# A change to a kernel

A Trainium2 kernel in Tile for eight cores. Each change is traced through the code before it is run; then its result is given, and at the end why.

## The inputs

From the reference program:

~~~python
D_MODEL = 1024
BATCH = 1
SEQ = 256
DEPTH = 1
HEAD_DIM = 64
FOX_HEADS = 8
NSA_HEADS = 8
NSA_KV_GROUPS = 2
NSA_HPG = NSA_HEADS // NSA_KV_GROUPS
FOX_WIDTH = FOX_HEADS * HEAD_DIM
NSA_WIDTH = NSA_HEADS * HEAD_DIM
NSA_KV_WIDTH = NSA_KV_GROUPS * HEAD_DIM
CMP_BLOCK = 32
CMP_STRIDE = 16
SEL_BLOCK = 64
SEL_TOPN = 16
WINDOW = 512
FOX_Q_BLOCK = 128
NSA_Q_BLOCK = 64
REL_BUCKETS = 32
REL_MAX_DIST = 128
N_EXPERTS = 32
TOP_K = 4
D_EXPERT = D_MODEL
SWIGLU_LIMIT = 7.0
SWIGLU_ALPHA = 1.702
MOE_BLOCK = 256
RMS_EPS = 1e-6
NEG = -1e30
BIG = 1e9
IN_SIZES = (FOX_WIDTH, FOX_WIDTH, FOX_WIDTH, FOX_HEADS, NSA_WIDTH,
            NSA_KV_WIDTH, NSA_KV_WIDTH, NSA_KV_WIDTH, NSA_KV_WIDTH, NSA_KV_WIDTH, NSA_KV_WIDTH,
            3 * NSA_HEADS, D_MODEL, D_MODEL)
IN_WIDTH = sum(IN_SIZES)
kernel_name = "hybrid_fox_nsa_moe_block"
_drawn_inputs = setup_float32
def setup_float32(seed: int = 0) -> dict:
    key = jax.random.key(0)
    ks = jax.random.split(key, 32)
    f32 = jnp.float32
    L, D, E, F = DEPTH, D_MODEL, N_EXPERTS, D_EXPERT
    def nrm(k, shape, s):
        return jax.random.normal(k, shape, f32) * s
    return {
        "x": nrm(ks[0], (BATCH, SEQ, D), 1.0),
        "c": nrm(ks[1], (BATCH, D), 1.0),
        "w_ada": nrm(ks[2], (L, D, 6 * D), 0.5 * D ** -0.5),
        "b_ada": nrm(ks[3], (L, 6 * D), 0.02),
        "g_mix_pre": 1.0 + nrm(ks[4], (L, D), 0.05),
        "g_mix_post": 1.0 + nrm(ks[5], (L, D), 0.05),
        "w_in": nrm(ks[6], (L, D, IN_WIDTH), D ** -0.5),
        "b_forget": jax.random.uniform(ks[7], (L, FOX_HEADS), f32, 3.0, 6.0),
        "pe_k": nrm(ks[8], (L, CMP_BLOCK, HEAD_DIM), 0.5),
        "pe_v": nrm(ks[9], (L, CMP_BLOCK, HEAD_DIM), 0.5),
        "w_cmp_k": nrm(ks[10], (L, CMP_BLOCK * HEAD_DIM, HEAD_DIM), (CMP_BLOCK * HEAD_DIM) ** -0.5),
        "w_cmp_v": nrm(ks[11], (L, CMP_BLOCK * HEAD_DIM, HEAD_DIM), (CMP_BLOCK * HEAD_DIM) ** -0.5),
        "w_fox_proj": nrm(ks[12], (L, FOX_WIDTH, D), FOX_WIDTH ** -0.5),
        "w_nsa_proj": nrm(ks[13], (L, NSA_WIDTH, D), NSA_WIDTH ** -0.5),
        "w_mix_out": nrm(ks[14], (L, D, D), D ** -0.5),
        "rel_bias": nrm(ks[15], (REL_BUCKETS, NSA_HEADS), 0.5),
        "g_ffn_pre": 1.0 + nrm(ks[16], (L, D), 0.05),
        "g_ffn_post": 1.0 + nrm(ks[17], (L, D), 0.05),
        "w_router": nrm(ks[18], (L, D, E), D ** -0.5),
        "b_router": nrm(ks[19], (L, E), 0.01),
        "w_gate": nrm(ks[20], (L, E, D, F), D ** -0.5),
        "b_gate": nrm(ks[21], (L, E, F), 0.01),
        "w_up": nrm(ks[22], (L, E, D, F), D ** -0.5),
        "b_up": nrm(ks[23], (L, E, F), 0.01),
        "w_down": nrm(ks[24], (L, E, F, D), F ** -0.5),
        "b_down": nrm(ks[25], (L, E, D), 0.01),
    }
def setup_float32(seed=0):
    import zlib
    import numpy as np
    out = dict(_drawn_inputs(seed))
    spreads = {}
    factors = {'pe_k': 8.0,
     'g_ffn_post': 4.176,
     'b_router': 3.065,
     'b_gate': 8.0,
     'b_up': 8.0,
     'b_down': 8.0}
    for name, (base, spread) in spreads.items():
        noise = np.random.default_rng([zlib.crc32(name.encode()), seed]).standard_normal(out[name].shape)
        drawn = base * np.exp(spread * noise) if base else spread * noise
        out[name] = __import__('jax').numpy.asarray(drawn.astype(out[name].dtype))
    for name, factor in factors.items():
        out[name] = (out[name] * factor).astype(out[name].dtype)
    return out
def setup_inputs():
    return {k: jnp.asarray(v).astype(jnp.bfloat16) for k, v in setup_float32(0).items()}
~~~

## The kernel

This version passes the check below. Parts that the changes do not touch are left out, as marked.

~~~python
import numpy as np
import ml_dtypes
import concourse.bass as bass
from concourse import mybir
# ... lines 5 to 10 stand in the diff
ALL8 = ("core_a", "core_b", "hbm")
GROUPS = [list(range(8))]
NEG = -1e30
def input_shard_spec():
    return {
        "w_ada": (None, None, ALL8),
        "b_ada": (None, ALL8),
        "b_forget": (None, ALL8),
        "w_fox_proj": (None, None, ALL8),
        "w_nsa_proj": (None, None, ALL8),
        "w_mix_out": (None, None, ALL8),
# ... lines 22 to 25 left out
        "b_gate": (None, ALL8, None),
        "b_up": (None, ALL8, None),
        "b_down": (None, ALL8, None),
    }
def _bf(a):
    return np.ascontiguousarray(np.asarray(a, np.float32).astype(ml_dtypes.bfloat16))
def _bucket(n):
    if n < 16:
        return n
    return min(31, 16 + int(np.log(n / 16.0) / np.log(8.0) * 16))
def _constants():
    i = np.arange(128)
    ident = (i[:, None] == i[None, :]).astype(np.float32)
    upper = (i[:, None] <= i[None, :]).astype(np.float32)
# ... lines 40 to 51 stand in the diff
        d = 255 - j
        if d >= 0:
            oh[_bucket(d), j] = 1.0
        else:
            oh[32, j] = NEG
# ... lines 57 to 65 stand in the diff
    w_in = ins["w_in"]
    cst_d = nc.inline_tensor(_constants(), name="cst_tab")
    oh_d = nc.inline_tensor(_onehot(), name="onehot_tab")
    toe_d = nc.dram_tensor("toeplitz_row", [1, 512], BF)
    keep = tc.alloc_tile_pool(name="keep", bufs=1)
    wring = tc.alloc_tile_pool(name="wring", bufs=5)
    work = tc.alloc_tile_pool(name="work", bufs=1)
    early = tc.alloc_tile_pool(name="early", bufs=1)
# ... lines 74 to 82 stand in the diff
    uo = cst[:, 128:384]
    upper = cst[:, 128:256]
# ... lines 85 to 111 stand in the diff
    wmg = early.tile([128, 8, 256], BF, name="wmg")
    r64 = pid * 64
    g64 = (pid // 4) * 64
# ... lines 115 to 179 stand in the diff
    V.memset(onesf[:], 1.0)
    def rstd_from(ss, o):
        S.activation(o, ss, ACT.Ln, bias=eps[0:o.shape[0], :], scale=1.0 / 1024.0)
# ... lines 183 to 188 stand in the diff
    S.activation(sg[:], psm[:, 0:8], ACT.Exp, scale=-1.0)
    V.tensor_scalar_add(sg[:], sg[:], 1.0)
    V.reciprocal(sg[:], sg[:])
    V.tensor_mul(sg[:], sg[:], psm[:, 0:8])
    chl = work.tile([128, 8, 2], BF, name="chl")
    V.tensor_copy(chl[:, :, 0], sg[:])
    V.tensor_sub(chl[:, :, 1], sg[:], chl[:, :, 0])
    junk = early.tile([128, 2, 1024], BF, name="junk")
    ssx = work.tile([128, 2], F32, name="ssx")
    S.activation(junk[:, 0, :], xt[:, 0, :], ACT.Square, accum_out=ssx[:, 0:1])
    V.scalar_tensor_tensor(junk[:, 1, :], xt[:, 1, :], 1.0, xt[:, 1, :], op0=ALU.mult, op1=ALU.mult, accum_out=ssx[:, 1:2])
# ... lines 200 to 202 left out
    pxt = [bank(4 + j, [128, 4, 256], BF, f"pxt{j}") for j in range(2)]
    for a in range(2):
        for k in range(8):
            T.transpose(pxt[k // 4][:, k % 4, 128 * a:128 * a + 128], xt[:, a, 128 * k:128 * k + 128], ident)
    prs = bank(2, [128, 256], F32, "prs")
    for a in range(2):
        T.matmul(prs[:, 128 * a:128 * a + 128], onesf[:], dg[:, a, :], start=True, stop=True)
    rsb = work.tile([128, 256], F32, name="rsb")
    rstd_from(prs[:], rsb[:])
    xnT = early.tile([128, 8, 256], F32, name="xnT")
    for j in range(2):
        V.tensor_mul(xnT[:, 4 * j:4 * j + 4, :], pxt[j][:], rsb[:].unsqueeze(1).to_broadcast([128, 4, 256]))
# ... lines 215 to 233 stand in the diff
        n = cc.remote_dma_broadcast_einops(ada[:], adao[:], remote_sem=rs, repeat="R p f -> S p R f")
        cc.wait_inc(rs, n, acquire=[ada[:]])
    adaf = ada[:].rearrange("p r f -> p (r f)")
    bm = work.tile([128, 2, 256], BF, name="bm")
    for a in range(2):
        src = toe_d[0, :]
        src = bass.AP(src.tensor, src.offset + 128 - 128 * a, [[1, 128], [1, 128 * (a + 1)]])
# ... lines 241 to 257 stand in the diff
    p2 = bank(4, [128, 2, 256], F32, "p2")
    for a in range(2):
        for k in range(8):
            T.matmul(pn[:, a, 0:196], hT[:, k, 128 * a:128 * a + 128], wn[:, k, :], start=(k == 0), stop=(k == 7))
    z = work.tile([128, 2], F32, name="z")
    V.tensor_scalar_add(z[:], pn[:, :, 192], bfg[:, 0:1])
    az = work.tile([128, 2], F32, name="az")
    V.scalar_tensor_tensor(az[:], z[:], -1.0, z[:], op0=ALU.mult, op1=ALU.max)
    S.activation(az[:], az[:], ACT.Exp, scale=-1.0)
    S.activation(az[:], az[:], ACT.Ln, bias=1.0)
    gts = work.tile([128, 2, 3], F32, name="gts")
    S.activation(gts[:], pn[:, :, 193:196], ACT.Exp, scale=-1.0)
    V.tensor_copy(vn[:, :, :, 0:64], pn[:, :, 0:192].rearrange("p a (m d) -> p a m d", m=3))
# ... lines 271 to 277 left out
    V.tensor_copy(nlb[:], nlh[:].rearrange("p a b -> p (a b)").unsqueeze(2).to_broadcast([128, 4, 128]))
    for k in range(8):
        T.matmul(p1[:, 0, :], wq[:, k, 0:128], hT[:, k, :], start=(k == 0), stop=(k == 7))
    S.mul(qT[:], p1[:, 0, :], 0.125)
    for k in range(8):
        T.matmul(p1[:, 1, :], wq[:, k, 128:256], hT[:, k, :], start=(k == 0), stop=(k == 7))
    V.tensor_copy(kT[:], p1[:, 1, :])
    for k in range(8):
        T.matmul(p2[64:128, 1, :], wq[:, k, 384:448], hT[:, k, :], start=(k == 0), stop=(k == 7))
    V.tensor_copy(wT[64:128, :], p2[64:128, 1, :])
    for k in range(8):
        T.matmul(p2[:, 0, :], wq[:, k, 256:384], hT[:, k, :], start=(k == 0), stop=(k == 7))
    S.copy(cT[:], p2[:, 0, :])
    gt = work.tile([128, 2, 4], F32, name="gt")
    V.memset(gt[:, :, 0:1], 1.0)
    V.tensor_scalar_add(gts[:], gts[:], 1.0)
    V.reciprocal(gt[:, :, 1:3], gts[:, :, 1:3])
    V.reciprocal(gt[:, :, 3:4], gts[:, :, 0:1])
    V.memset(gt[0:31, 0, 3:4], 0.0)
    COL = [slice(0, 128), slice(128, 384)]
    lg = [bank(m, [128, 384], F32, f"lg{m}") for m in range(3)]
    for m, kk in ((1, kT), (2, wT)):
        for b in range(2):
            q = qT[64:128, 128 * b:128 * b + 128]
            n = 128 * (b + 1)
            c0 = COL[b].start
            T.matmul(lg[m][:, c0:c0 + n], q, kk[64:128, 0:n], start=True, stop=False)
            T.matmul(lg[m][:, c0:c0 + n], flip, bm[:, b, 0:n], start=False, stop=True)
    for b in range(2):
        q = qT[0:64, 128 * b:128 * b + 128]
        L = lg[0]
        n = 128 * (b + 1)
        c0 = COL[b].start
        T.matmul(L[:, c0:c0 + n], q, kT[0:64, 0:n], start=True, stop=False)
        T.matmul(L[:, c0 + n - 128:c0 + n], ident, cmask, start=False, stop=False)
        for hl in range(2):
            T.matmul(L[:, c0:c0 + n], nlb[:, 2 * hl, :], uo[:, 0:n], start=False, stop=(hl == 1 and b == 0))
            if b == 1:
                T.matmul(L[:, c0 + 128:c0 + 256], nlb[:, 2 * hl + 1, :], upper, start=False, stop=(hl == 1))
# ... lines 317 to 376 stand in the diff
        for b in range(2):
            o = po[b][:, m, 0:65]
            T.matmul(o, pT[m][:, 128 * b:128 * b + 128], vn[:, 0, m, :], start=True, stop=(b == 0))
            if b:
                T.matmul(o, pT[m][:, 256:384], vn[:, 1, m, :], start=False, stop=True)
# ... lines 382 to 401 stand in the diff
        cc.wait_inc(rs, n, acquire=[oall[:]])
    mgs = work.tile([128, 2, 256], F32, name="mgs")
    S.activation(mgs[:], pmg[:], ACT.Exp, scale=-1.0)
    V.tensor_scalar_add(mgs[:], mgs[:], 1.0)
    V.reciprocal(mgs[:], mgs[:])
    pyf = [bank(3, [128, 256], F32, "pyf"), bank(2, [128, 256], F32, "pyn")]
    for s in range(2):
# ... lines 409 to 419 stand in the diff
        cc.wait_inc(rs, n, acquire=[mall[:]])
    xoT = keep.tile([128, 8, 32], F32, name="xoT")
    pxo = bank(4, [128, 8, 32], BF, "pxo")
    for k in range(8):
        T.transpose(pxo[:, k, :], xo[:, 128 * k:128 * k + 128], ident[0:32, 0:32])
    V.tensor_copy(xoT[:], pxo[:])
    pcol2 = bank(5, [128, 64], BF, "pcol2")
    T.transpose(pcol2[:], rows2[:], ident[0:64, 0:64])
    bgu = keep.tile([128, 64], F32, name="bgu")
# ... lines 429 to 431 left out
    V.tensor_mul(gg1[:], adaf[:, 16:24], cols[:, 8:16])
    a2 = work.tile([128, 8], F32, name="a2")
    V.scalar_tensor_tensor(a2[:], adaf[:, 32:40], 1.0, cols[:, 16:24], op0=ALU.add, op1=ALU.mult)
    gg2 = work.tile([128, 8], F32, name="gg2")
    V.tensor_mul(gg2[:], adaf[:, 40:48], cols[:, 24:32])
    wrf = work.tile([128, 8, 32], F32, name="wrf")
    V.tensor_copy(wrf[:], wrt[:])
    self32 = work.tile([8, 128], F32, name="self32")
    V.tensor_copy(self32[:], selq[0:8, :])
    blkf = keep.tile([128, 128], F32, name="blkf")
    V.tensor_copy(blkf[:], blk)
    pg = bank(7, [8, 128], F32, "pg")
# ... lines 444 to 446 left out
    pg2 = bank(7, [128, 128], F32, "pg2")
    T.matmul(pg2[:], self32[:], g2r[:], start=True, stop=True)
    gg2n = keep.tile([128, 128], F32, name="gg2n")
    V.tensor_copy(gg2n[:], pg2[:])
    pmx = bank(0, [128, 256], F32, "pmx")
    for k in range(8):
        T.matmul(pmx[:], wmx[:, k, :], mall[:, k, :], start=(k == 0), stop=(k == 7))
# ... lines 454 to 460 left out
    def bc_tok(t):
        return t.unsqueeze(2).to_broadcast([128, 8, 32])
    def bc_chunk(t):
        return t.unsqueeze(1).to_broadcast([128, 8, 32])
    sq = work.tile([128, 8, 32], BF, name="sq")
    pss = bank(1, [128, 32], F32, "pss")
    rs1 = work.tile([128, 32], F32, name="rs1")
    x2 = keep.tile([128, 8, 32], F32, name="x2")
    S.activation(sq[:], mo[:], ACT.Square)
    for k in range(8):
        T.matmul(pss[:], ones, sq[:, k, :], start=(k == 0), stop=(k == 7))
# ... lines 472 to 476 left out
    pss2 = bank(2, [128, 32], F32, "pss2")
# ... lines 478 to 480 left out
    for k in range(8):
        T.matmul(pss2[:], ones, sq2[:, k, :], start=(k == 0), stop=(k == 7))
# ... lines 483 to 487 left out
    S.copy(h2b[:], h2[:].rearrange("p q (a i) -> p a i q", a=2))
    plr = bank(5, [32, 32], F32, "plr")
    for k in range(8):
        T.matmul(plr[:], h2[:, k, :], wrf[:, k, :], start=(k == 0), stop=False)
    T.matmul(plr[:], ones[0:1, 0:32], brt[:], start=False, stop=True)
    ph = bank(6, [128, 2, 128], BF, "ph")
    for a in range(2):
        T.transpose(ph[:, a, :], h2b[:, a].rearrange("p i q -> p (i q)"), ident)
# ... lines 496 to 502 left out
    S.activation(er[:], lr[:], ACT.Exp, bias=nm0[:])
    h2n = work.tile([128, 2, 128], BF, name="h2n")
    S.copy(h2n[:], ph[:])
    em = work.tile([32, 32], F32, name="em")
    es = work.tile([32, 1], F32, name="es")
    V.scalar_tensor_tensor(em[:], lr[:], mx8[:, 3:4], er[:], op0=ALU.is_ge, op1=ALU.mult, accum_out=es[:])
# ... lines 509 to 511 left out
    h2all = keep.tile([128, 2, 1024], BF, name="h2all")
    wall = keep.tile([128, 2, 32], F32, name="wall")
    with tc.collective(replica_groups=GROUPS, shared_outs=[h2all[:], wall[:]], sems=2) as cc:
        s1, s2 = cc.sems
        n2 = cc.remote_dma_broadcast_einops(wall[:], wr[:], remote_sem=s2, repeat="R (a i) e -> S (R i) a e", sizes={"a": 2})
        n1 = 0
        for a in range(2):
            n1 += cc.remote_dma_broadcast_einops(h2all[:, a, :], h2n[:, a, :], remote_sem=s1, repeat="R (i q) d -> S (R i) (q d)", sizes={"q": 8})
        cc.wait_inc(s2, n2, acquire=[wall[:]])
        cc.wait_inc(s1, n1, acquire=[h2all[:]])
    pe2 = bank(4, [128, 2, 128], F32, "pe2")
# ... lines 523 to 526 left out
    x2n = keep.tile([128, 2, 128], F32, name="x2n")
    V.tensor_copy(x2n[:], pe2[:])
    ps.release()
    early.release()
    work.release()
    late = tc.alloc_tile_pool(name="late", bufs=1, reuse_waits="tile")
    wring2 = tc.alloc_tile_pool(name="wring2", bufs=2, reuse_waits="tile")
    for i in range(5, 7):
        load_expert(i, wring2)
    for i in range(7, 12):
        load_expert(i, wring)
    pm = tc.alloc_tile_pool(name="psM", bufs=1, space=bass.MemoryType.PSUM)
# ... lines 539 to 552 stand in the diff
    V.tensor_scalar(sl[:], w4[:], 0.0, None, op0=ALU.is_gt)
    prk = mbank(0, [128, 2, 4], F32, "prk")
    T.matmul(prk[:, 0, :], ustrict, sl[:, 0, :], start=True, stop=True)
    T.matmul(prk[:, 1, :], ones, sl[:, 0, :], start=True, stop=False)
    T.matmul(prk[:, 1, :], ustrict, sl[:, 1, :], start=False, stop=True)
# ... lines 558 to 595 stand in the diff
    wsl = late.tile([128, 2, 4], F32, name="wsl")
    w4t = late.tile([4, 2, 128], BF, name="w4t")
    PT = late.tile([128, 2, 4, 256], BF, name="PT")
    xgb = [late.tile([128, 8, 256], BF, name=f"xg{j}") for j in range(2)]
    def gather(e):
        xg = xgb[e % 2]
        for kk in range(4):
            px = mbank(kk % 2, [128, 2, 256], F32, "pgx")
# ... lines 604 to 615 stand in the diff
            for bl in range(2):
                first = True
                for a in range(2):
                    for hl in range(2):
# ... lines 620 to 626 stand in the diff
        V.tensor_copy(w4t[:], pwt[:])
    def transposes(e):
        ppt = mbank(6 + e % 2, [128, 2, 256], BF, "ppt")
        for bl in range(2):
            for a in range(2):
                T.transpose(ppt[:, bl, 128 * a:128 * a + 128], P[:, a, e, 128 * bl:128 * bl + 128], ident)
        V.tensor_copy(PT[:, :, e, :], ppt[:])
    def gate_up(e):
# ... lines 635 to 642 stand in the diff
            gs, us, th = gub[fp % 2]
            for w, p in ((wg, pgt), (wu, put)):
                for ff in range(2):
                    f = 2 * fp + ff
                    for k in range(8):
                        T.matmul(p[:, ff, :].shape_from_register(s1["T"]), w[:, k, 128 * f:128 * f + 128],
                                 xg[:, k, :].shape_from_register(s1["T"]), start=(k == 0), stop=(k == 7))
            for ff in range(2):
                f = 8 * e + 2 * fp + ff
                V.tensor_scalar(gs[:, ff, :].shape_from_register(s1["V"]), pgt[:, ff, :].shape_from_register(s1["V"]),
# ... lines 653 to 662 stand in the diff
        py = [mbank(4 + hf, [128, 512], F32, "pyd") for hf in range(2)]
        for k in range(8):
            for hf in range(2):
                T.matmul(py[hf][:], at[:, k, 0:128], wd[:, k, 512 * hf:512 * hf + 512], start=(k == 0), stop=(k == 7))
        S.activation(ys[:, e, 0, 0:512], py[0][:], ACT.Copy, scale=wsl[:, 0, e:e + 1])
        V.tensor_scalar_mul(ys[:, e, 0, 512:1024], py[1][:], wsl[:, 0, e:e + 1])
# ... lines 669 to 695 stand in the diff
    for a in range(2):
        for hf in range(2):
            pc_ = mbank(2 * a + hf, [128, 512], F32, f"pc_{a}{hf}")
            pq[a, hf] = pc_
# ... lines 700 to 706 stand in the diff
    down(3)
    down_past128(3)
    acc = late.tile([128, 2, 1024], BF, name="acc")
# ... lines 710 to 716 stand in the diff
            (V.tensor_copy if hf else S.copy)(acc[:, a, 512 * hf:512 * hf + 512], pc_[:])
    yr = late.tile([128, 2, 128], F32, name="yr")
    yrb = late.tile([128, 2, 128], BF, name="yrb")
    with tc.collective(replica_groups=GROUPS, shared_outs=[yrb[:]], shared_ins=[acc[:]], sems=1) as cc:
        (rs,) = cc.sems
        n = 0
        for a in range(2):
            n += cc.remote_dma_broadcast_einops(yrb[:, a, :], acc[:, a, :], remote_sem=rs, reduce="R (S i) (q d) -> S (i q) d", op=ALU.add, sizes={"q": 8})
        cc.wait_inc(rs, n, acquire=[yrb[:]], acquire_for_writing=[acc[:]])
    sy = late.tile([128, 2], F32, name="sy")
# ... lines 727 to 730 left out
    ry = late.tile([128, 2], F32, name="ry")
    rstd_from(psy[:], ry[:])
    for a in range(2):
        V.scalar_tensor_tensor(yr[:, a, :], yrb[:, a, :], ry[:, a:a + 1], gg2n[:], op0=ALU.mult, op1=ALU.mult)
    fo = late.tile([128, 2, 128], BF, name="fo")
    V.tensor_add(fo[:], yr[:], x2n[:])
    fall = late.tile([128, 2, 1024], BF, name="fall")
# ... lines 738 to 743 left out
    for a in range(2):
        dst = out[0, :, :].rearrange("(r a i) d -> a r i d", r=8, a=2)[a]
        for r in range(8):
            (SY if r % 2 else S).dma_start(out=dst[r], in_=fall[16 * r:16 * r + 16, a, :])
    pm.release()
    wring2.release()
    late.release()
    wring.release()
    keep.release()
~~~

## The check

Each version is built for the chip and then run in the instruction-level simulator with its race detector on. The run must end, and the outputs must be finite and agree with the reference within bounds. A version can fail by a data race, a semaphore race, a deadlock, NaN or inf, wrong values, a read of memory that it has not written, or a refusal by the build. The simulator fills memory that was never written with NaN and refuses most reads of bytes that still belong to an earlier tile. Tile gives a tile its slot at its first write; tiles of one tag take their slots in the order in which the code first writes them, while other ready work may be reordered; a deadlock over slots is found when the kernel is built. The race detector takes semaphore waits and drains, with what follows from them, as order. Queue order serves between TensorE's matmuls and transposes, except in the row-tile case below; on another engine it does not order a compute instruction's write after an earlier compute instruction's read, whatever the distance. It also counts as data races, when nothing orders them, two engines on one PSUM bank and 32-partition quadrant, reads included; two matmuls from different row tiles of one tiling mode into one bank and quadrant; and two Pool instructions in which different Q7 cores both read or both write the same 16 partitions, the cores being counted from each operand's start partition. A wait on an engine's compute instruction covers its earlier compute instructions. Most reads of SBUF or PSUM bytes last written under another tensor's name are refused, padding included.

## Change 1, to the kernel above

~~~diff
--- before.py
+++ after.py
@@ -5,6 +5,7 @@
 BF = mybir.dt.bfloat16
 F32 = mybir.dt.float32
 I32 = mybir.dt.int32
+F16 = mybir.dt.float16
 ACT = mybir.ActivationFunctionType
 ALU = mybir.AluOpType
 AX = mybir.AxisListType
@@ -40,12 +41,12 @@
     ustrict = (i[:, None] < i[None, :]).astype(np.float32)
     ones = np.ones((128, 128), np.float32)
     cmask = np.where(i[None, :] <= i[:, None], 0.0, NEG).astype(np.float32)
-    iota = np.broadcast_to(i[None, :], (128, 128)).astype(np.float32)
+    iota = np.broadcast_to(np.arange(256)[None, :], (128, 256)).astype(np.float32)
     blk = (i[:, None] // 8 == i[None, :] // 8).astype(np.float32)
     sel = np.zeros((128, 128), np.float32)
     for q in range(8):
         sel[q, q::8] = 1.0
-    return _bf(np.concatenate([ident, upper, ones, ustrict, cmask, iota, blk, sel, ident[::-1]], axis=1))
+    return _bf(np.concatenate([ident, upper, ones, ustrict, cmask, blk, sel, ident[::-1], iota], axis=1))
 def _onehot():
     oh = np.zeros((33, 511), np.float32)
     for j in range(511):
@@ -57,9 +58,9 @@
     return _bf(oh)
 def kernel(tc, ins, outs):
     nc = tc.nc
-    ET = mybir.EngineType
-    with tc.manual_schedule(engines={ET.PE, ET.Activation, ET.DVE, ET.SP, ET.Pool}):
+    with tc.manual_schedule(engines={ET.PE, ET.Activation, ET.DVE, ET.SP}):
         _kernel(tc, nc, ins, outs)
+ET = mybir.EngineType
 def _kernel(tc, nc, ins, outs):
     out = outs[0]
     V, S, G, T, SY = nc.vector, nc.scalar, nc.gpsimd, nc.tensor, nc.sync
@@ -74,9 +75,22 @@
     ps = tc.alloc_tile_pool(name="ps", bufs=1, space=bass.MemoryType.PSUM)
     def bank(i, shape, dt, name):
         return ps.tile(shape, dt, name=name, tag=f"b{i}")
+    flight = []
+    def sp_load(o, i, cost):
+        d = SY.dma_start(out=o, in_=i)
+        flight.append((d, cost))
+        tot = 0.0
+        for p, c in reversed(flight):
+            tot += c
+            if tot > 4.2 and p is not d:
+                tc.add_manual_dep(
+                    d.ins, p.ins.name,
+                    mybir.DependencyInfo(mybir.DependencyClass.Sync, mybir.DependencyReason.DATA),
+                    reason="bounded queue")
+                break
     crow = early.tile([8, 128], BF, name="crow")
-    SY.dma_start(out=crow[:], in_=ins["c"][0, :].rearrange("(c p) -> c p", p=128))
-    cst = keep.tile([128, 1152], BF, name="cst")
+    sp_load(crow[:], ins["c"][0, :].rearrange("(c p) -> c p", p=128), 0.1)
+    cst = keep.tile([128, 1280], BF, name="cst")
     S.dma_start(out=cst[:, 0:128], in_=cst_d[:, 0:128])
     S.preload_act_table_set("natural_log_exp_and_others")
     ident = cst[:, 0:128]
@@ -85,27 +99,31 @@
     ones = cst[:, 256:384]
     ustrict = cst[:, 384:512]
     cmask = cst[:, 512:640]
-    iota = cst[:, 640:768]
-    blk = cst[:, 768:896]
-    selq = cst[:, 896:1024]
-    flip = cst[:, 1024:1152]
+    blk = cst[:, 640:768]
+    selq = cst[:, 768:896]
+    flip = cst[:, 896:1024]
+    iota = cst[:, 1024:1280]
     xt = early.tile([128, 2, 1024], BF, name="xt")
     for a in range(2):
-        SY.dma_start(out=xt[:, a, :], in_=ins["x"][0, 128 * a:128 * a + 128, :])
+        sp_load(xt[:, a, :], ins["x"][0, 128 * a:128 * a + 128, :], 0.8)
     wada = early.tile([128, 8, 768], BF, name="wada")
     for h in range(4):
-        SY.dma_start(
-            out=wada[:, 2 * h:2 * h + 2, :],
-            in_=ins["w_ada"][0, 256 * h:256 * h + 256, :].rearrange("(c p) f -> p c f", p=128))
+        sp_load(wada[:, 2 * h:2 * h + 2, :],
+                ins["w_ada"][0, 256 * h:256 * h + 256, :].rearrange("(c p) f -> p c f", p=128), 1.2)
     rows1 = early.tile([38, 128], BF, name="rows1")
+    G.dma_start(out=rows1[32:38, :], in_=ins["b_ada"][0, :].rearrange("(c p) -> c p", p=128))
     for k, nm in enumerate(("g_mix_pre", "g_mix_post", "g_ffn_pre", "g_ffn_post")):
         G.dma_start(out=rows1[8 * k:8 * k + 8, :], in_=ins[nm][0, :].rearrange("(c p) -> c p", p=128))
-    G.dma_start(out=rows1[32:38, :], in_=ins["b_ada"][0, :].rearrange("(c p) -> c p", p=128))
     oh = early.tile([33, 511], BF, name="oh")
     S.dma_start(out=oh[:], in_=oh_d[:, :])
     rb = early.tile([33, 1], BF, name="rb")
     V.memset(rb[:], 1.0)
     S.dma_start(out=rb[0:32, :], in_=ins["rel_bias"][:, :])
+    bfg = early.tile([128, 1], BF, name="bfg")
+    G.dma_start(out=bfg[:], in_=ins["b_forget"][:, :].to_broadcast([128, 1]))
+    pe = early.tile([32, 128], BF, name="pe")
+    G.dma_start(out=pe[:, 0:64], in_=ins["pe_k"][0, :, :])
+    G.dma_start(out=pe[:, 64:128], in_=ins["pe_v"][0, :, :])
     pid = nc.partition_id()
     wq = early.tile([128, 8, 448], BF, name="wq")
     wn = early.tile([128, 8, 196], BF, name="wn")
@@ -115,65 +133,56 @@
     def wcol(off, n):
         return w_in[0, :, bass.ds(off, n)].rearrange("(c p) f -> p c f", p=128)
     with nc.allow_non_contiguous_dma(reason="one column"):
-        SY.dma_start(out=wn[:, :, 192:193], in_=wcol(pid + 1536, 1))
-    SY.dma_start(out=wn[:, :, 193:196], in_=wcol(pid * 3 + 2824, 3))
-    SY.dma_start(out=wn[:, :, 0:64], in_=wcol(r64 + 1024, 64))
-    SY.dma_start(out=wn[:, :, 64:128], in_=wcol(g64 + 2440, 64))
-    SY.dma_start(out=wn[:, :, 128:192], in_=wcol(g64 + 2696, 64))
-    SY.dma_start(out=wq[:, :, 0:64], in_=wcol(r64, 64))
-    SY.dma_start(out=wq[:, :, 64:128], in_=wcol(r64 + 1544, 64))
-    SY.dma_start(out=wq[:, :, 128:192], in_=wcol(r64 + 512, 64))
-    SY.dma_start(out=wq[:, :, 192:256], in_=wcol(g64 + 2312, 64))
-    SY.dma_start(out=wq[:, :, 384:448], in_=wcol(g64 + 2568, 64))
-    SY.dma_start(out=wq[:, :, 256:320], in_=wcol(g64 + 2056, 64))
-    SY.dma_start(out=wq[:, :, 320:384], in_=wcol(g64 + 2184, 64))
-    S.dma_start(out=cst[:, 128:1152], in_=cst_d[:, 128:1152])
-    bfg = early.tile([128, 1], BF, name="bfg")
-    S.dma_start(out=bfg[:], in_=ins["b_forget"][:, :].to_broadcast([128, 1]))
-    pe = early.tile([32, 128], BF, name="pe")
-    S.dma_start(out=pe[:, 0:64], in_=ins["pe_k"][0, :, :])
-    S.dma_start(out=pe[:, 64:128], in_=ins["pe_v"][0, :, :])
+        sp_load(wn[:, :, 192:193], wcol(pid + 1536, 1), 0.45)
+    sp_load(wn[:, :, 193:196], wcol(pid * 3 + 2824, 3), 0.45)
+    sp_load(wn[:, :, 0:64], wcol(r64 + 1024, 64), 0.73)
+    sp_load(wn[:, :, 64:128], wcol(g64 + 2440, 64), 0.73)
+    sp_load(wn[:, :, 128:192], wcol(g64 + 2696, 64), 0.73)
+    sp_load(wq[:, :, 0:64], wcol(r64, 64), 0.73)
+    sp_load(wq[:, :, 64:128], wcol(r64 + 1544, 64), 0.73)
+    sp_load(wq[:, :, 128:192], wcol(r64 + 512, 64), 0.73)
+    sp_load(wq[:, :, 192:256], wcol(g64 + 2312, 64), 0.73)
+    sp_load(wq[:, :, 384:448], wcol(g64 + 2568, 64), 0.73)
+    sp_load(wq[:, :, 256:320], wcol(g64 + 2056, 64), 0.73)
+    sp_load(wq[:, :, 320:384], wcol(g64 + 2184, 64), 0.73)
+    sp_load(cst[:, 128:1280], cst_d[:, 128:1280], 0.9)
     wc = early.tile([128, 32, 128], BF, name="wc")
     G.memset(wc[0:64, :, 0:64], 0.0)
     G.memset(wc[64:128, :, 64:128], 0.0)
-    SY.dma_start(out=wc[0:64, :, 64:128], in_=ins["w_cmp_k"][0, :, :].rearrange("(j d) e -> d j e", d=64))
-    SY.dma_start(out=wc[64:128, :, 0:64], in_=ins["w_cmp_v"][0, :, :].rearrange("(j d) e -> d j e", d=64))
-    SY.dma_start(out=wmg[:, :, 0:128], in_=wcol(pid * 128 + 2848, 128))
-    SY.dma_start(out=wmg[:, :, 128:256], in_=wcol(pid * 128 + 3872, 128))
+    sp_load(wc[0:64, :, 64:128], ins["w_cmp_k"][0, :, :].rearrange("(j d) e -> d j e", d=64), 1.46)
+    sp_load(wc[64:128, :, 0:64], ins["w_cmp_v"][0, :, :].rearrange("(j d) e -> d j e", d=64), 1.46)
+    sp_load(wmg[:, :, 0:128], wcol(pid * 128 + 2848, 128), 1.46)
+    sp_load(wmg[:, :, 128:256], wcol(pid * 128 + 3872, 128), 1.46)
     wfn = early.tile([128, 8, 128], BF, name="wfn")
-    SY.dma_start(out=wfn[0:64], in_=ins["w_fox_proj"][0, :, :].rearrange("(h d) f -> d h f", d=64))
-    SY.dma_start(out=wfn[64:128], in_=ins["w_nsa_proj"][0, :, :].rearrange("(h d) f -> d h f", d=64))
+    sp_load(wfn[0:64], ins["w_fox_proj"][0, :, :].rearrange("(h d) f -> d h f", d=64), 0.73)
+    sp_load(wfn[64:128], ins["w_nsa_proj"][0, :, :].rearrange("(h d) f -> d h f", d=64), 0.73)
     wmx = early.tile([128, 8, 128], BF, name="wmx")
-    SY.dma_start(out=wmx[:], in_=ins["w_mix_out"][0, :, :].rearrange("(c p) f -> p c f", p=128))
+    sp_load(wmx[:], ins["w_mix_out"][0, :, :].rearrange("(c p) f -> p c f", p=128), 1.46)
     xo = early.tile([32, 1024], BF, name="xo")
-    SY.dma_start(out=xo[:], in_=ins["x"][0, bass.ds(pid * 32, 32), :])
+    sp_load(xo[:], ins["x"][0, bass.ds(pid * 32, 32), :], 0.2)
     wrt = early.tile([128, 8, 32], BF, name="wrt")
-    SY.dma_start(out=wrt[:], in_=ins["w_router"][0, :, :].rearrange("(c p) e -> p c e", p=128))
+    sp_load(wrt[:], ins["w_router"][0, :, :].rearrange("(c p) e -> p c e", p=128), 0.45)
     brt = early.tile([1, 32], BF, name="brt")
-    SY.dma_start(out=brt[:], in_=ins["b_router"][:, :])
+    sp_load(brt[:], ins["b_router"][:, :], 0.1)
     rows2 = early.tile([64, 128], BF, name="rows2")
-    SY.dma_start(out=rows2[0:32, :], in_=ins["b_gate"][0, :, :].rearrange("e (c p) -> (e c) p", p=128))
-    SY.dma_start(out=rows2[32:64, :], in_=ins["b_up"][0, :, :].rearrange("e (c p) -> (e c) p", p=128))
+    sp_load(rows2[0:32, :], ins["b_gate"][0, :, :].rearrange("e (c p) -> (e c) p", p=128), 0.1)
+    sp_load(rows2[32:64, :], ins["b_up"][0, :, :].rearrange("e (c p) -> (e c) p", p=128), 0.1)
     bdn = keep.tile([4, 1024], BF, name="bdn")
-    SY.dma_start(out=bdn[:], in_=ins["b_down"][0, :, :])
+    sp_load(bdn[:], ins["b_down"][0, :, :], 0.1)
     wexp = []
     worder = [(e, nm) for e in range(4) for nm in ("w_gate", "w_up", "w_down")]
-    pieces = []
-    DEPTH = 5
     def load_expert(i, pool):
         e, nm = worder[i]
         w = pool.tile([128, 8, 1024], BF, name="wexp", tag="wexp")
         for k in range(8):
-            d = SY.dma_start(out=w[:, k, :], in_=ins[nm][0, e, 128 * k:128 * k + 128, :])
-            if len(pieces) >= DEPTH:
-                tc.add_manual_dep(
-                    d.ins, pieces[-DEPTH].ins.name,
-                    mybir.DependencyInfo(mybir.DependencyClass.Sync, mybir.DependencyReason.DATA),
-                    reason="bounded queue")
-            pieces.append(d)
+            sp_load(w[:, k, :], ins[nm][0, e, 128 * k:128 * k + 128, :], 0.8)
         wexp.append(w)
     for i in range(5):
         load_expert(i, wring)
+    gub = [[keep.tile([128, 2, 256], BF, name=f"gub{j}_{v}") for v in range(3)] for j in range(2)]
+    for j in range(2):
+        for v in range(3):
+            V.memset(gub[j][v][:], 0.0)
     eps = keep.tile([128, 1], F32, name="eps")
     V.memset(eps[:], 1e-6)
     onesf = work.tile([128, 128], F32, name="onesf")
@@ -183,6 +192,8 @@
         S.activation(o, o, ACT.Exp, scale=-0.5)
     identf = keep.tile([128, 128], F32, name="identf")
     V.tensor_copy(identf[:], ident)
+    identh = work.tile([128, 128], F16, name="identh")
+    V.tensor_copy(identh[:], ident)
     psm = bank(0, [128, 160], BF, "psm")
     T.transpose(psm[:, 0:8], crow[:], ident[0:8, 0:8])
     sg = work.tile([128, 8], F32, name="sg")
@@ -215,19 +226,19 @@
     T.transpose(psm[:, 8:46], rows1[:], ident[0:38, 0:38])
     cols = keep.tile([128, 38], F32, name="cols")
     V.tensor_copy(cols[:], psm[:, 8:46])
+    pada = bank(1, [128, 6, 2], F32, "pada")
+    for k in range(8):
+        for m in range(6):
+            T.matmul(pada[:, m, :], wada[:, k, 128 * m:128 * m + 128], chl[:, k, :], start=(k == 0 and m == 0), stop=(k == 7), skip_group_check=True)
+    adao = work.tile([128, 6], F32, name="adao")
+    V.tensor_add(adao[:], pada[:, :, 0], cols[:, 32:38])
+    V.tensor_add(adao[:], adao[:], pada[:, :, 1])
     ptz = bank(3, [1, 511], F32, "ptz")
     T.matmul(ptz[:], rb[:], oh[:], start=True, stop=True)
     tzr = work.tile([1, 512], BF, name="tzr")
     V.memset(tzr[:], 0.0)
     V.tensor_copy(tzr[:, 0:511], ptz[:])
     G.dma_start(out=toe_d[:, :], in_=tzr[:])
-    pada = bank(1, [128, 6, 2], F32, "pada")
-    for k in range(8):
-        for m in range(6):
-            T.matmul(pada[:, m, :], wada[:, k, 128 * m:128 * m + 128], chl[:, k, :], start=(k == 0 and m == 0), stop=(k == 7), skip_group_check=True)
-    adao = work.tile([128, 6], F32, name="adao")
-    V.tensor_add(adao[:], pada[:, :, 0], cols[:, 32:38])
-    V.tensor_add(adao[:], adao[:], pada[:, :, 1])
     ada = keep.tile([128, 8, 6], F32, name="ada")
     with tc.collective(replica_groups=GROUPS, shared_outs=[ada[:]], sems=1) as cc:
         (rs,) = cc.sems
@@ -241,17 +252,17 @@
         G.dma_start(out=bm[:, a, 0:128 * (a + 1)], in_=src)
     a1 = work.tile([128, 8], F32, name="a1")
     V.scalar_tensor_tensor(a1[:], adaf[:, 8:16], 1.0, cols[:, 0:8], op0=ALU.add, op1=ALU.mult)
-    hT = early.tile([128, 8, 256], BF, name="hT")
+    hT = early.tile([128, 8, 256], F16, name="hT")
     for k in range(8):
         if k % 2 == 0:
             V.tensor_scalar(hT[:, k, :], xnT[:, k, :], a1[:, k:k + 1], adaf[:, k:k + 1], op0=ALU.mult, op1=ALU.add)
         else:
             S.activation(hT[:, k, :], xnT[:, k, :], ACT.Identity, scale=a1[:, k:k + 1], bias=adaf[:, k:k + 1])
-    qT = work.tile([128, 256], BF, name="qT")
-    kT = work.tile([128, 256], BF, name="kT")
-    cT = work.tile([128, 256], BF, name="cT")
-    wT = work.tile([128, 256], BF, name="wT")
-    vn = work.tile([128, 2, 3, 65], BF, name="vn")
+    qT = work.tile([128, 256], F16, name="qT")
+    kT = work.tile([128, 256], F16, name="kT")
+    cT = work.tile([128, 256], F16, name="cT")
+    wT = work.tile([128, 256], F16, name="wT")
+    vn = work.tile([128, 2, 3, 65], F16, name="vn")
     V.memset(vn[:, :, :, 64:65], 1.0)
     pn = bank(6, [128, 2, 256], F32, "pn")
     p1 = bank(7, [128, 2, 256], F32, "p1")
@@ -317,60 +328,57 @@
     ppe = bank(5, [128, 32], BF, "ppe")
     T.transpose(ppe[:], pe[:], ident[0:32, 0:32])
     pet = work.tile([128, 32], BF, name="pet")
-    S.copy(pet[:], ppe[:])
+    V.tensor_copy(pet[:], ppe[:])
     pc = bank(3, [128, 32], F32, "pc")
     for j in range(32):
-        T.matmul(pc[:, 16:17], wc[:, j, :], pet[:, j:j + 1], start=(j == 0), stop=(j == 31))
-    pec = work.tile([128, 1], F32, name="pec")
-    S.copy(pec[:], pc[:, 16:17])
-    pcc = bank(5, [128, 16], F32, "pcc")
+        T.matmul(pc[:, 0:15], wc[:, j, :], cT[:, j:j + 225:16], start=(j == 0), stop=(j == 31))
+    pcp = bank(5, [128, 1], F32, "pcp")
     for j in range(32):
-        T.matmul(pcc[:, 0:15], wc[:, j, :], cT[:, j:j + 225:16], start=(j == 0), stop=(j == 31))
+        T.matmul(pcp[:], wc[:, j, :], pet[:, j:j + 1], start=(j == 0), stop=(j == 31))
     nmx = work.tile([128, 2, 4], F32, name="nmx")
-    pb = [work.tile([128, 384], BF, name=f"pb{m}") for m in range(3)]
-    def softmax(m, b):
-        V.tensor_reduce(nmx[:, b, m:m + 1], lg[m][:, COL[b]], AX.X, ALU.max, negate=True)
-        S.activation(pb[m][:, COL[b]], lg[m][:, COL[b]], ACT.Exp, bias=nmx[:, b, m:m + 1])
-    for b in range(2):
-        softmax(1, b)
-    ckv = work.tile([128, 16], BF, name="ckv")
-    V.tensor_scalar_add(ckv[:, 0:15], pcc[:, 0:15], pec[:, 0:1])
-    pvc = bank(4, [16, 64], BF, "pvc")
-    T.transpose(pvc[0:15, :], ckv[0:64, 0:15], ident[0:64, 0:64])
-    vc = work.tile([16, 65], BF, name="vc")
-    V.memset(vc[:, 64:65], 1.0)
+    pb = [work.tile([128, 384], F16, name=f"pb{m}") for m in range(3)]
     bmc = work.tile([128, 16], BF, name="bmc")
     V.memset(bmc[:], NEG)
     V.tensor_copy(bmc[:, 0:7], bm[:, 0, 31:128:16])
-    for b in range(2):
-        softmax(2, b)
+    for m in (1, 2, 0):
+        for b in range(2):
+            V.tensor_reduce(nmx[:, b, m:m + 1], lg[m][:, COL[b]], AX.X, ALU.max, negate=True)
+        for b in range(2):
+            S.activation(pb[m][:, COL[b]], lg[m][:, COL[b]], ACT.Exp, bias=nmx[:, b, m:m + 1])
+    pec = work.tile([128, 1], F32, name="pec")
+    V.tensor_copy(pec[:], pcp[:])
+    ckv = work.tile([128, 16], F16, name="ckv")
+    V.tensor_scalar_add(ckv[:, 0:15], pc[:, 0:15], pec[:, 0:1])
+    pvc = bank(4, [16, 64], F16, "pvc")
+    T.transpose(pvc[0:15, :], ckv[0:64, 0:15], identh[0:64, 0:64])
+    vc = work.tile([16, 65], F16, name="vc")
+    V.memset(vc[:, 64:65], 1.0)
     V.tensor_copy(vc[0:15, 0:64], pvc[0:15, :])
-    for b in range(2):
-        softmax(0, b)
     lc = bank(3, [128, 2, 16], F32, "lc")
     for b in range(2):
         q = qT[64:128, 128 * b:128 * b + 128]
         T.matmul(lc[:, b, 0:15], q, ckv[64:128, 0:15], start=True, stop=False)
         T.matmul(lc[:, b, 0:15], flip, bm[:, 1, 31:256:16] if b else bmc[:, 0:15], start=False, stop=True)
-    pcb = work.tile([128, 2, 16], BF, name="pcb")
+    pcb = work.tile([128, 2, 16], F16, name="pcb")
     for b in range(2):
         V.tensor_reduce(nmx[:, b, 3:4], lc[:, b, 0:15], AX.X, ALU.max, negate=True)
+    for b in range(2):
         S.activation(pcb[:, b, 0:15], lc[:, b, 0:15], ACT.Exp, bias=nmx[:, b, 3:4])
     pmg = bank(6, [128, 2, 256], F32, "pmg")
     for s in range(2):
         for k in range(8):
             T.matmul(pmg[:, s, :], wmg[:, k, 128 * s:128 * s + 128], hT[:, k, :], start=(k == 0), stop=(k == 7))
-    ppA = bank(4, [128, 2, 384], BF, "ppA")
-    ppB = bank(5, [128, 2, 384], BF, "ppB")
+    ppA = bank(4, [128, 2, 384], F16, "ppA")
+    ppB = bank(5, [128, 2, 384], F16, "ppB")
     dstp = {1: ppA[:, 0, :], 2: ppA[:, 1, :], 0: ppB[:, 0, :]}
-    pT = [work.tile([128, 384], BF, name=f"pT{m}") for m in range(3)]
+    pT = [work.tile([128, 384], F16, name=f"pT{m}") for m in range(3)]
     for m in (1, 2, 0):
         for j in range(3):
-            T.transpose(dstp[m][:, 128 * j:128 * j + 128], pb[m][:, 128 * j:128 * j + 128], ident)
-        V.tensor_copy(pT[m][:], dstp[m])
-    for b in range(2):
-        T.transpose(ppB[0:15, 1, 128 * b:128 * b + 128], pcb[:, b, 0:15], ident)
-    pcT = work.tile([16, 256], BF, name="pcT")
+            T.transpose(dstp[m][:, 128 * j:128 * j + 128], pb[m][:, 128 * j:128 * j + 128], identh[:])
+        (S.copy if m == 2 else V.tensor_copy)(pT[m][:], dstp[m])
+    for b in range(2):
+        T.transpose(ppB[0:15, 1, 128 * b:128 * b + 128], pcb[:, b, 0:15], identh[:])
+    pcT = work.tile([16, 256], F16, name="pcT")
     S.copy(pcT[0:15, :], ppB[0:15, 1, 0:256])
     po = [bank(1 + b, [128, 4, 66], F32, f"po{b}") for b in range(2)]
     for m in (1, 2, 0):
@@ -382,20 +390,25 @@
     for b in range(2):
         T.matmul(po[b][:, 3, 0:65], pcT[0:15, 128 * b:128 * b + 128], vc[0:15, :], start=True, stop=True)
     rg = work.tile([128, 2, 4], F32, name="rg")
-    on = work.tile([128, 2, 128], BF, name="on")
+    on = work.tile([128, 2, 128], F16, name="on")
     ot = work.tile([128, 2, 64], F32, name="ot")
-    pot = bank(0, [128, 2, 128], BF, "pot")
+    pot = bank(0, [128, 2, 128], F16, "pot")
     for b in range(2):
         V.reciprocal(rg[:, b, :], po[b][:, :, 64])
-        V.tensor_mul(rg[:, b, :], rg[:, b, :], gt[:, b, :])
+    V.tensor_mul(rg[:], rg[:], gt[:])
+    for b in range(2):
         S.activation(on[:, b, 0:64], po[b][:, 0, 0:64], ACT.Copy, scale=rg[:, b, 0:1])
+    for b in range(2):
         V.tensor_scalar_mul(ot[:, b, :], po[b][:, 1, 0:64], rg[:, b, 1:2])
+    for b in range(2):
         V.scalar_tensor_tensor(ot[:, b, :], po[b][:, 2, 0:64], rg[:, b, 2:3], ot[:, b, :], op0=ALU.mult, op1=ALU.add)
+    for b in range(2):
         V.scalar_tensor_tensor(on[:, b, 64:128], po[b][:, 3, 0:64], rg[:, b, 3:4], ot[:, b, :], op0=ALU.mult, op1=ALU.add)
-        T.transpose(pot[:, b, :], on[:, b, :], ident)
-    ob = work.tile([128, 256], BF, name="ob")
+    for b in range(2):
+        T.transpose(pot[:, b, :], on[:, b, :], identh[:])
+    ob = work.tile([128, 256], F16, name="ob")
     V.tensor_copy(ob[:], pot[:].rearrange("p b q -> p (b q)"))
-    oall = work.tile([128, 8, 256], BF, name="oall")
+    oall = work.tile([128, 8, 256], F16, name="oall")
     with tc.collective(replica_groups=GROUPS, shared_outs=[oall[:]], sems=1) as cc:
         (rs,) = cc.sems
         n = cc.remote_dma_broadcast_einops(oall[:], ob[:], remote_sem=rs, repeat="R p f -> S p R f")
@@ -409,11 +422,11 @@
         for h in range(8):
             T.matmul(pyf[s][:], wfn[64 * s:64 * s + 64, h, :], oall[64 * s:64 * s + 64, h, :], start=(h == 0), stop=(h == 7))
     m1 = work.tile([128, 2, 256], F32, name="m1")
-    mb = work.tile([128, 256], BF, name="mb")
+    mb = work.tile([128, 256], F16, name="mb")
     for s in range(2):
         V.tensor_mul(m1[:, s, :], pyf[s][:], mgs[:, s, :])
     V.tensor_add(mb[:], m1[:, 0, :], m1[:, 1, :])
-    mall = work.tile([128, 8, 256], BF, name="mall")
+    mall = work.tile([128, 8, 256], F16, name="mall")
     with tc.collective(replica_groups=GROUPS, shared_outs=[mall[:]], sems=1) as cc:
         (rs,) = cc.sems
         n = cc.remote_dma_broadcast_einops(mall[:], mb[:], remote_sem=rs, repeat="R p f -> S p R f")
@@ -539,14 +552,8 @@
     def mbank(i, shape, dt, name):
         return pm.tile(shape, dt, name=name, tag=f"m{i}")
     actT = [late.tile([128, 8, 256], BF, name=f"actT{j}") for j in range(2)]
-    gub = [[late.tile([128, 2, 256], BF, name=f"gub{j}_{v}") for v in range(3)] for j in range(2)]
     ys = late.tile([128, 4, 2, 1024], BF, name="ys")
-    for j in range(2):
-        V.memset(actT[j][:], 0.0)
-        for v in range(3):
-            V.memset(gub[j][v][:], 0.0)
-    G.memset(ys[:, :, 1, :], 0.0)
-    S.preload_act_table(ACT.Tanh)
+    S.preload_act_table(ACT.Sigmoid)
     w4 = late.tile([128, 2, 4], F32, name="w4")
     V.tensor_copy(w4[:], wall[:, :, bass.ds(pid * 4, 4)])
     sl = late.tile([128, 2, 4], BF, name="sl")
@@ -558,38 +565,32 @@
     pcn = mbank(1, [128, 4], F32, "pcn")
     for a in range(2):
         T.matmul(pcn[:], ones, sl[:, a, :], start=(a == 0), stop=(a == 1))
-    cnt = late.tile([1, 8], I32, name="cnt")
-    cnf = late.tile([1, 8], F32, name="cnf")
-    V.tensor_scalar_max(cnf[:, 0:4], pcn[0:1, :], 1.0)
-    V.tensor_scalar(cnf[:, 4:8], cnf[:, 0:4], 128.5, 511.0, op0=ALU.is_gt, op1=ALU.mult)
-    V.tensor_scalar_add(cnf[:, 4:8], cnf[:, 4:8], 1.0)
-    V.tensor_copy(cnt[:], cnf[:])
+    cnt = late.tile([1, 4], I32, name="cnt")
+    V.tensor_scalar_max(cnt[:], pcn[0:1, :], 1.0)
     rk = late.tile([128, 2, 4], F32, name="rk")
     V.scalar_tensor_tensor(rk[:], prk[:], 1.0, sl[:], op0=ALU.add, op1=ALU.mult)
     V.tensor_scalar_add(rk[:], rk[:], -1.0)
-    iota2 = late.tile([128, 256], F32, name="iota2")
-    V.tensor_copy(iota2[:, 0:128], iota)
-    V.tensor_scalar_add(iota2[:, 128:256], iota, 128.0)
     P = late.tile([128, 2, 4, 256], BF, name="P")
+    def onehot(e):
+        for a in range(2):
+            V.tensor_scalar(P[:, a, e, :], iota, rk[:, a, e:e + 1], None, op0=ALU.is_equal)
+    _, nreg = nc.values_load_multi_w_load_instructions(
+        cnt[0:1, 0:4], engines=[ET.PE, ET.DVE, ET.Activation], min_val=1, max_val=256, skip_runtime_bounds_check_because="a count of 256 tokens, at least one")
+    onehot(0)
     shp = {}
-    for eng, key in ((T, "T"), (V, "V"), (S, "S")):
-        for e in range(4):
-            nreg = eng.value_load(cnt[0:1, e:e + 1], min_val=1, max_val=256)
-            r1 = eng.shape_register(2 * e)
-            shp[key, e, 1] = r1
-            eng.move_shape([r1], [[(1, nreg)]])
+    def shapes(e):
+        for eng, key in ((T, "T"), (V, "V"), (S, "S")):
+            r = [eng.shape_register(3 * e + j) for j in range(3)]
+            past = ((nreg[e] - 1) // 128) * 511 + 1
             if key == "T":
-                oreg = eng.value_load(cnt[0:1, 4 + e:5 + e], min_val=1, max_val=512)
-                r2 = eng.shape_register(2 * e + 1)
-                eng.move_shape([r2], [[(1, oreg)]])
-                shp[key, e, 2] = r2
+                eng.move_shape([r[0], r[2]], [[(1, nreg[e])], [(1, past)]])
+            elif key == "V":
+                eng.move_shape([r[0], r[1], r[2]], [[(1, nreg[e])], [(1, nreg[e]), (256, 2)], [(1, past)]])
             else:
-                r2 = eng.shape_register(2 * e + 1)
-                eng.move_shape([r2], [[(256, 2), (1, nreg)]])
-                shp[key, e, 2] = r2
-    for e in range(4):
-        for a in range(2):
-            V.tensor_scalar(P[:, a, e, :], iota2[:], rk[:, a, e:e + 1], None, op0=ALU.is_equal)
+                eng.move_shape([r[0], r[1]], [[(1, nreg[e])], [(1, nreg[e]), (256, 2)]])
+            shp[key, e] = r
+    shapes(0)
+    onehot(1)
     w4b = late.tile([128, 2, 2, 4], BF, name="w4b")
     V.tensor_copy(w4b[:, 0], w4[:])
     V.tensor_sub(w4b[:, 1], w4[:], w4b[:, 0])
@@ -604,12 +605,12 @@
             for k2 in range(2):
                 k = 2 * kk + k2
                 for a in range(2):
-                    T.matmul(px[:, k2, :].shape_from_register(shp["T", e, 1]), h2all[:, a, 128 * k:128 * k + 128],
-                             P[:, a, e, :].shape_from_register(shp["T", e, 1]), start=(a == 0), stop=(a == 1))
+                    T.matmul(px[:, k2, :].shape_from_register(shp["T", e][0]), h2all[:, a, 128 * k:128 * k + 128],
+                             P[:, a, e, :].shape_from_register(shp["T", e][0]), start=(a == 0), stop=(a == 1))
             if kk % 2:
-                V.tensor_copy(xg[:, 2 * kk:2 * kk + 2, :].shape_from_register(shp["V", e, 2]), px[:].shape_from_register(shp["V", e, 2]))
+                V.tensor_copy(xg[:, 2 * kk:2 * kk + 2, :].shape_from_register(shp["V", e][1]), px[:].shape_from_register(shp["V", e][1]))
             else:
-                S.activation(xg[:, 2 * kk:2 * kk + 2, :].shape_from_register(shp["S", e, 2]), px[:].shape_from_register(shp["S", e, 2]), ACT.Copy)
+                S.activation(xg[:, 2 * kk:2 * kk + 2, :].shape_from_register(shp["S", e][1]), px[:].shape_from_register(shp["S", e][1]), ACT.Copy)
     def slots():
         pws = mbank(6, [128, 2, 4], F32, "pws")
         for e in range(4):
@@ -620,7 +621,7 @@
                         T.matmul(pws[:, bl, e:e + 1], P[:, a, e, 128 * bl:128 * bl + 128], w4b[:, hl, a, e:e + 1],
                                  start=first, stop=(a == 1 and hl == 1))
                         first = False
-        V.tensor_scalar_mul(wsl[:], pws[:], 0.5)
+        V.tensor_copy(wsl[:], pws[:])
         pwt = mbank(7, [4, 2, 128], F32, "pwt")
         for a in range(2):
             T.transpose(pwt[:, a, :], w4[:, a, :], identf[:])
@@ -635,8 +636,8 @@
         wg, wu = wexp[3 * e:3 * e + 2]
         xg = xgb[e % 2]
         at = actT[e % 2]
-        s1 = {k: shp[k, e, 1] for k in "TVS"}
-        s2 = {k: shp[k, e, 2] for k in "VS"}
+        s1 = {k: shp[k, e][0] for k in "TVS"}
+        s2 = {k: shp[k, e][1] for k in "VS"}
         for fp in range(4):
             pgt = mbank(fp % 2, [128, 2, 256], F32, "pgt")
             put = mbank(2 + fp % 2, [128, 2, 256], F32, "put")
@@ -653,10 +654,10 @@
                                 bgu[:, f:f + 1], 7.0, op0=ALU.add, op1=ALU.min)
                 S.activation(us[:, ff, :].shape_from_register(s1["S"]), put[:, ff, :].shape_from_register(s1["S"]),
                              ACT.Identity, bias=bgu[:, 32 + f:33 + f])
-            S.activation(th[:].shape_from_register(s2["S"]), gs[:].shape_from_register(s2["S"]), ACT.Tanh, scale=0.851)
+            S.activation(th[:].shape_from_register(s2["S"]), gs[:].shape_from_register(s2["S"]), ACT.Sigmoid, scale=1.702)
             V.tensor_scalar(us[:].shape_from_register(s2["V"]), us[:].shape_from_register(s2["V"]), 8.0, -6.0, op0=ALU.min, op1=ALU.max)
             V.tensor_mul(us[:], us[:], gs[:])
-            V.scalar_tensor_tensor(at[:, 2 * fp:2 * fp + 2, :], th[:], 1.0, us[:], op0=ALU.add, op1=ALU.mult)
+            V.tensor_mul(at[:, 2 * fp:2 * fp + 2, :], th[:], us[:])
     def down(e):
         wd = wexp[3 * e + 2]
         at = actT[e % 2]
@@ -669,27 +670,25 @@
     def down_past128(e):
         wd = wexp[3 * e + 2]
         at = actT[e % 2]
-        sh = shp["T", e, 2]
+        sh = shp["T", e][2]
         for hf in range(2):
             py = mbank(6 + hf, [128, 512], F32, "pyo")
             for k in range(8):
                 T.matmul(py[:].shape_from_register(sh), at[:, k, 128:256], wd[:, k, 512 * hf:512 * hf + 512].shape_from_register(sh),
                          start=(k == 0), stop=(k == 7))
-            V.tensor_scalar_mul(ys[:, e, 1, 512 * hf:512 * hf + 512].shape_from_register(shv[e]), py[:].shape_from_register(shv[e]), wsl[:, 1, e:e + 1])
-    shv = []
-    for e in range(4):
-        oreg = V.value_load(cnt[0:1, 4 + e:5 + e], min_val=1, max_val=512)
-        r = V.shape_register(8 + e)
-        V.move_shape([r], [[(1, oreg)]])
-        shv.append(r)
+            V.tensor_scalar_mul(ys[:, e, 1, 512 * hf:512 * hf + 512].shape_from_register(shp["V", e][2]), py[:].shape_from_register(shp["V", e][2]), wsl[:, 1, e:e + 1])
     gather(0)
-    slots()
-    for e in range(4):
-        transposes(e)
     for e in range(4):
         gate_up(e)
+        if e == 0:
+            onehot(2)
+            onehot(3)
+            slots()
         if e < 3:
+            shapes(e + 1)
             gather(e + 1)
+        transposes(e)
+        if e < 3:
             down(e)
             down_past128(e)
     pq = {}
@@ -700,7 +699,7 @@
             T.matmul(pc_[:], w4t[:, a, :], bdn[:, 512 * hf:512 * hf + 512], start=True, stop=False)
             for e in range(3):
                 T.matmul(pc_[:], PT[:, 0, e, 128 * a:128 * a + 128], ys[:, e, 0, 512 * hf:512 * hf + 512], start=False, stop=False)
-                sh = shp["T", e, 2]
+                sh = shp["T", e][2]
                 T.matmul(pc_[:].shape_from_register(sh), PT[:, 1, e, 128 * a:128 * a + 128],
                          ys[:, e, 1, 512 * hf:512 * hf + 512].shape_from_register(sh), start=False, stop=False)
     S.preload_act_table_set("natural_log_exp_and_others")
@@ -710,7 +709,7 @@
     for a in range(2):
         for hf in range(2):
             pc_ = pq[a, hf]
-            sh = shp["T", 3, 2]
+            sh = shp["T", 3][2]
             T.matmul(pc_[:].shape_from_register(sh), PT[:, 1, 3, 128 * a:128 * a + 128],
                      ys[:, 3, 1, 512 * hf:512 * hf + 512].shape_from_register(sh), start=False, stop=False)
             T.matmul(pc_[:], PT[:, 0, 3, 128 * a:128 * a + 128], ys[:, 3, 0, 512 * hf:512 * hf + 512], start=False, stop=True)
~~~

### Trace

1. Hunks in order.
   - F16 is added. `iota` becomes 256 wide at the end of the constant table, and `cst` grows from 1152 to 1280 columns.
   - Pool leaves `manual_schedule`, and `ET` moves to module level.
   - `sp_load` replaces plain SP loads and the five-piece bound; `bfg` and `pe` go to Pool, and `cst[:, 128:1280]` goes to SP.
   - `gub` moves from `late` to `keep`; `identh` is new.
   - `pada` precedes `ptz`.
   - `hT`, `qT`, `kT`, `cT`, `wT`, `vn`, `pb`, `ckv`, `vc`, `pcb`, `pT`, `pcT`, `on`, `ob`, `oall`, `mb` and `mall` become F16.
   - Banks 3 and 5 swap roles (`pc`, `pcp`), and the softmax loops are regrouped.
   - Memsets of `actT` and `ys` go, and Tanh becomes Sigmoid.
   - Counts load through one multi-engine call; shape registers become `3 * e + j`.
   - `onehot`, `slots`, `transposes` and `shapes` are interleaved with the experts.

2. Constants. The new order is ident 0, upper 128, ones 256, ustrict 384, cmask 512, blk 640, selq 768, flip 896, iota 1024:1280. The slices match the concatenation: 9 blocks by 128 minus the old iota is 8 × 128 = 1024, plus 256 gives 1280. Values 0 to 255 are exact in bf16. The two loads cover 0:128 and 128:1280, so every column has a writer.

3. `sp_load`. Can the added edge point forward or at itself? `flight` holds only earlier DMAs plus `d`, and `p is not d` excludes itself. At `wada` h=3 the running costs are 1.2, 2.4, 3.6, 4.8, so the edge goes to h=0. For expert pieces at 0.8, the sixth piece back gives 4.8, so the edge goes five back. All edges point backwards on the SP queue, so they add no cycle by themselves. Pieces 7 to 11 in `wring` also wait for readers of the older slots, and those readers need only loads issued earlier: `gate_up(0)` needs 0 and 1, `down(0)` needs 2.

4. Pool without manual order. Its work is loads, two `wc` memsets, `toe_d`, `bm` and the collectives. The bm read uses `bass.AP(src.tensor, ...)` on `toe_d`, whose write is a DMA, so it already needed a tracked edge, since queue position does not order this DMA's read after that DMA's write. The collectives follow one another through data: `ada`, `hT`, `oall`, `mall`, `h2n`. The `wc` memsets cover partitions 0:64 and 64:128, disjoint partitions. They depend on nothing, so SP waiting for them cannot close a loop.

5. Space. `keep` gains 6 × 1024 bytes plus 256 during the early phase, and `work` gains 256 for `identh`. Listing the visible tiles gives about 82 KB for `wring`, 64 KB `early`, 38 KB `work` and 20 KB `keep`, roughly 204 KB against about 212,800 usable bytes. Some tiles are in lines left out, so the total is not exact, but the gap is about 8 KB. The late phase shrinks.

6. F16 operands. Transposes take `pb`, `pcb`, `on`, `ckv` with `identh` into F16 PSUM tiles, so input, identity and output agree. `pe`, `crow` and `rows1` stay BF with `ident`. Matmuls such as `wn` with `hT`, `wfn` with `oall`, or `wc` with `cT` mix bf16 and fp16. The Trainium skill does not say that two 16-bit types may not meet; products accumulate in fp32. NEG stays in BF tables (`cmask`, `oh`, `bmc`), so no fp16 overflow arises; `pb` and `pcb` are exponentials at most 1.

7. Banks 3, 4, 5. `ppe` (5) is read by V into `pet`, then `pcp` takes 5; `pc` takes 3 after `ptz`. V then runs the six reductions, `pec`, `ckv`; PE runs `pvc` (4), then `lc` (3) after `ckv` has read `pc`. V's reductions need only `lg`, already issued on PE. `ppB` takes 5 after `pec` has read `pcp`. No engine waits on a later item of its own queue.

8. Two engines on one bank. `S.copy` of `ppA[:, 1, :]` (m=2) can come near the V copy of `ppA[:, 0, :]`; both read bank 4. The Trainium skill's PSUM page makes even two reads a collision. Both are accesses to one tile, and Tile orders any two engines on one bank of a tensor; the same covers `po[b]`, read by S for `on` and by V for `ot`. Grouping by `b` changes only program order. `V.tensor_mul(rg[:], rg[:], gt[:])` follows both reciprocals.

9. Counts and shape registers. `cnt` [1,4] I32 gets max(count, 1), integers exact in fp32. For n=100, past = (99//128)·511+1 = 1; n=128 gives 1; n=129 gives 512; n=256 gives 512. That equals the old rule. Indices run 0 to 11, as the highest V index 8+3 did. T sets slots 0 and 2, V sets 0, 1, 2, S sets 0 and 1. Uses: T [0],[2]; V [0],[1],[2]; S [0],[1]. All are set, and `shapes(e + 1)` precedes `gather(e + 1)`.

10. Does `[(1, nreg[e]), (256, 2)]` in place of `[(256, 2), (1, nreg)]` visit other elements? Input and output take the same register, and both orders name {i + 256·j}. The step 256 fits `px`, `xg` and `gub`, all 256 wide. If the builder constrains dim order, no printed line shows it.

11. Removed memsets. `V.tensor_mul(at[:, 2 * fp:2 * fp + 2, :], th[:], us[:])` writes all 256 columns for fp 0 to 3, so `actT` is complete before `down`. `th`, `us` and `gs` beyond n hold zeros or earlier experts' finite values thanks to the `gub` memsets. For `ys[:, e, 1]` with n ≤ 128, V writes column 512·hf only and the combine reads exactly that column under the same past value; n > 128 writes all 512. Its rows are finite because `wsl` is zero for empty slots, and `PT` is zero there.

12. Expert loop. e=0: `gather(0)` and `gate_up(0)` use P[...,0,...], from `onehot(0)`. Then onehot 2 and 3 precede `slots()`, which reads all four. `wsl` is written before `down(0)`. Middle, e=1: `gather(2)` fills `xgb[0]`, whose last reader was `gate_up(0)`; `transposes(1)` uses bank 7, `pyo` 6 and 7, each after V's earlier read. Last, e=3: `transposes(3)` runs before the combine, whose `pc_` tiles take banks 0 to 3 after `gate_up(3)`. V's `slots` copies come before the gather copies, as on PE, so no bank cycle appears.

13. Sigmoid algebra. (1 + tanh(0.851g))·0.5 equals sigmoid(1.702g). The factor 0.5 leaves `wsl` in the same hunk, so values hold.

14. Weighing. No fault is established. The least certain points are the mixed 16-bit matmuls and the reversed shape pairs, both builder matters. The riskiest new access is the read of the un-zeroed `ys[:, e, 1, ...]`, closed by the write under `shp["V", e][2]` with the same `past` as the reader's. The forecast is that the version passes.

Verdict before the run: it passes the check (chance of passing: 77 in 100).

### Result

The version passed the check.

## Why change 1 passed

A near version read memory that it had not written, or went out of bounds:

~~~text
concourse.bass_interp.WorkerFailure: Worker process crashed during simulation: 1 (exit code 1), 2 (exit code 1), 3 (exit code 1), 4 (exit code 1), 5 (exit code 1), 6 (exit code 1), 7 (exit code 1), 8 (exit code 1)
Worker 1 raised RuntimeError: Attempt to read data for psum tensor pws_1179 (id: 50) accessed memory that's potentially conflicting with
- pss_749 (line 77, id: 31)
(The other workers' errors are in this exception's `raised`, and on stderr.)
~~~

From that version to this one:

~~~diff
--- before.py
+++ after.py
@@ -622,5 +622,5 @@
                                  start=first, stop=(a == 1 and hl == 1))
                         first = False
-            V.tensor_copy(wsl[:], pws[:])
+        V.tensor_copy(wsl[:], pws[:])
         pwt = mbank(7, [4, 2, 128], F32, "pwt")
         for a in range(2):
~~~

The narrow place is `slots()`. `pws` is `[128, 2, 4]`, eight columns. Each pass of `for e in range(4)` writes two of them, `pws[:, bl, e:e + 1]` for `bl` 0 and 1, each summed by four matmuls over `a` and `hl`. `V.tensor_copy(wsl[:], pws[:])` reads all eight. In this version it stands after the `e` loop, so every column has been written under the name `pws` before the read. `start=first` opens each column's sum only after the previous column's four matmuls, so no unfinished sum loses its bits.

The near version had the same copy one level deeper, inside the `e` loop. After `e` = 0 it read eight columns with two written. The other six still held bytes of an earlier tile. The message says this: reading `pws_1179` touched memory "potentially conflicting with" `pss_749`, the earlier `pss` tile. It names the tensors, not the instruction; but the full-width copy is the only instruction in the code that reads `pws` out of PSUM, and the diff moves only that line.

The deciding rule comes from the check and the message: most reads of bytes last written under another tensor's name are refused. The near version's result on a chip is not run; its last copy, after `e` = 3, would likely overwrite the early values.

The trace in hindsight. Step 12 came nearest: it puts `onehot` 2 and 3 before `slots()` and `wsl` before `down(0)`, but never counts the eight `pws` columns against the copy. It also says that `gate_up(0)` uses `P`; that function does not read `P`, it reads `xg`, which `gather(0)` fills with the help of `P`.

Step 11, "Its rows are finite because `wsl` is zero": a zero scale does not make a NaN finite. What keeps them finite is the `gub` memsets, which the same step cites, and the full-width writes of `at`.

Step 13, "in the same hunk": the 0.5 leaves in the hunk of `slots()`, while Sigmoid replaces Tanh in that of `gate_up`.

Step 5's total rested partly on left-out lines, and step 10 left open whether the builder constrains the dimension order. The pass does not confirm the total; it shows that the tiles fit, and that the order and the mixed 16-bit matmuls of step 6 are accepted, for build and simulator only.

To carry over. When a change edits a full-width copy out of a PSUM tile that a loop fills column by column, check by its indentation that it runs after the last trip, and count the columns written by then.
